# A change to a kernel

A Trainium2 kernel in Tile for eight cores. Each change is traced through the code before it is run; then its result is given, and at the end why.

## The inputs

From the reference program:

~~~python
D_MODEL = 1024
BATCH = 1
SEQ = 1024
DEPTH = 1
GRID_W = 64
CTX_LEN = 256
D_MIX = D_MODEL
D_SGU = D_MIX // 2
SGU_HEADS = 4
SGU_HEAD_DIM = D_SGU // SGU_HEADS
CHUNK = 128
D_LRU = D_MIX - D_SGU
LRU_HEADS = 8
LRU_HEAD_DIM = D_LRU // LRU_HEADS
CONV_W = 4
CONV_PAD = (1, 2)
RG_C = 8.0
N_EXPERTS = 16
EC_FACTOR = 2
D_EXPERT = 2048
N_MOD = 6
D_IN = 2 * D_SGU + 2 * D_LRU
EPS = 1e-6
kernel_name = "hybrid_sgu_rglru_ecmoe_dit"
_drawn_inputs = setup_float32
def setup_float32(seed: int = 0) -> dict:
    key = jax.random.key(0)
    ks = jax.random.split(key, 32)
    f32 = jnp.float32
    def nrm(k, shape, scale):
        return jax.random.normal(k, shape, f32) * scale
    a0 = jax.random.uniform(ks[20], (DEPTH, 2, D_LRU), f32, 0.9, 0.999)
    p = a0 ** (1.0 / RG_C)
    rg_lam = jnp.log(p) - jnp.log1p(-p)
    return {
        "x": nrm(ks[0], (BATCH, SEQ, D_MODEL), 1.0),
        "c": nrm(ks[1], (BATCH, D_MODEL), 1.0),
        "ctx": nrm(ks[2], (BATCH, CTX_LEN, D_MODEL), 1.0),
        "c_ctx": nrm(ks[3], (D_MODEL,), 1.0),
        "w_mod": nrm(ks[4], (DEPTH, D_MODEL, N_MOD * D_MODEL), 0.5 * D_MODEL ** -0.5),
        "b_mod": nrm(ks[5], (DEPTH, N_MOD * D_MODEL), 0.02),
        "norm1_g": 1.0 + nrm(ks[6], (DEPTH, D_MODEL), 0.02),
        "norm2_g": 1.0 + nrm(ks[7], (DEPTH, D_MODEL), 0.02),
        "w_in": nrm(ks[8], (DEPTH, D_MODEL, D_IN), D_MODEL ** -0.5),
        "sgu_g": 1.0 + nrm(ks[9], (DEPTH, D_SGU), 0.02),
        "sgu_w": nrm(ks[10], (DEPTH, SGU_HEADS, CHUNK, CHUNK), CHUNK ** -0.5),
        "sgu_b": 1.0 + nrm(ks[11], (DEPTH, SGU_HEADS, CHUNK), 0.02),
        "conv_w": nrm(ks[12], (DEPTH, CONV_W, D_LRU), CONV_W ** -0.5),
        "conv_b": nrm(ks[13], (DEPTH, D_LRU), 0.02),
        "rg_wa": nrm(ks[14], (DEPTH, 2, LRU_HEADS, LRU_HEAD_DIM, LRU_HEAD_DIM), LRU_HEAD_DIM ** -0.5),
        "rg_ba": nrm(ks[15], (DEPTH, 2, D_LRU), 0.02),
        "rg_wi": nrm(ks[16], (DEPTH, 2, LRU_HEADS, LRU_HEAD_DIM, LRU_HEAD_DIM), LRU_HEAD_DIM ** -0.5),
        "rg_bi": nrm(ks[17], (DEPTH, 2, D_LRU), 0.02),
        "rg_lam": rg_lam,
        "w_out": nrm(ks[18], (DEPTH, D_MIX, D_MODEL), D_MIX ** -0.5),
        "w_router": nrm(ks[19], (DEPTH, D_MODEL, N_EXPERTS), D_MODEL ** -0.5),
        "w1": nrm(ks[21], (DEPTH, N_EXPERTS, D_MODEL, D_EXPERT), D_MODEL ** -0.5),
        "w3": nrm(ks[22], (DEPTH, N_EXPERTS, D_MODEL, D_EXPERT), D_MODEL ** -0.5),
        "w2": nrm(ks[23], (DEPTH, N_EXPERTS, D_EXPERT, D_MODEL), D_EXPERT ** -0.5),
        "final_g": 1.0 + nrm(ks[24], (D_MODEL,), 0.02),
    }
def setup_float32(seed=0):
    import zlib
    import numpy as np
    out = dict(_drawn_inputs(seed))
    spreads = {}
    factors = {'norm1_g': 4.958,
     'norm2_g': 8.0,
     'sgu_g': 8.0,
     'sgu_b': 8.0,
     'rg_ba': 8.0,
     'rg_bi': 8.0,
     'final_g': 2.839}
    for name, (base, spread) in spreads.items():
        noise = np.random.default_rng([zlib.crc32(name.encode()), seed]).standard_normal(out[name].shape)
        drawn = base * np.exp(spread * noise) if base else spread * noise
        out[name] = __import__('jax').numpy.asarray(drawn.astype(out[name].dtype))
    for name, factor in factors.items():
        out[name] = (out[name] * factor).astype(out[name].dtype)
    return out
def setup_inputs():
    return {k: jnp.asarray(v).astype(jnp.bfloat16) for k, v in setup_float32(0).items()}
~~~

## The kernel

This version passes the check below.

~~~python
import ml_dtypes
import numpy as np
from concourse import bass, mybir
from concourse.replica_groups import get_cc_xor_peer_info
BF = mybir.dt.bfloat16
F32 = mybir.dt.float32
AF = mybir.ActivationFunctionType
ALU = mybir.AluOpType
AX = mybir.AxisListType
MESH = ("core_a", "core_b", "hbm")
RG = [list(range(8))]
EPS = 1e-6
NSLOT = 10
NLATE = 4
def input_shard_spec():
    return {
        "x": (None, MESH, None),
        "c": (None, MESH),
        "c_ctx": (MESH,),
        "w_mod": (None, MESH, None),
        "w1": (None, MESH, None, None),
        "w3": (None, MESH, None, None),
        "w2": (None, MESH, None, None),
    }
def _static_table():
    i = np.arange(128)
    ident = np.eye(128)
    iota = np.broadcast_to(i[None, :], (128, 128))
    later = -(i[None, :] <= i[:, None]).astype(np.float32)
    ones = np.ones((128, 128))
    return np.concatenate([ident, iota, later, ones], axis=1).astype(ml_dtypes.bfloat16)
def _core_table():
    t = np.zeros((8, 128, 68), np.float32)
    for r in range(8):
        t[r, :, 2 * r] = 1.0
        t[r, :, 16 + 2 * r + 1] = 1.0
        t[r, :, 32 + 7 + r] = 1.0
        t[r, :, 48 + 14 - r] = 1.0
        t[r, :, 64] = 0.0 if r == 0 else 1.0
        t[r, :, 65] = 0.0 if r == 7 else 1.0
    return t
def kernel(tc, ins, outs):
    nc = tc.nc
    out = outs[0]
    sync_dep = mybir.DependencyInfo(mybir.DependencyClass.Sync, mybir.DependencyReason.DATA)
    V, S, G, T = nc.vector, nc.scalar, nc.gpsimd, nc.tensor
    stat_d = nc.inline_tensor(_static_table(), name="stat_tab")
    core_d = nc.inline_tensor(_core_table(), name="core_tab")
    pid = nc.sync.partition_id()
    wpool_cm = tc.sbuf_pool(name="wts", bufs=1)
    wpool = wpool_cm.__enter__()
    cpool_cm = tc.sbuf_pool(name="keep", bufs=1)
    cp = cpool_cm.__enter__()
    ps_cm = tc.psum_pool(name="ps", bufs=6)
    pp = ps_cm.__enter__()
    def ps(shape=(128, 512), dt=F32):
        return pp.tile(list(shape), dt, name="ps", tag="ps", bufs=6)
    def acc(shape=(128, 512), dt=F32):
        return pp.tile(list(shape), dt, name="acc", tag="acc", bufs=2)
    def keep_warm(p, n, w=512):
        for _ in range(n):
            T.matmul(p[:, 0:w], lhsT=stat[:, 0:128], rhs=stat[:, 0:w], start=True, stop=True, skip_group_check=True)
    mix_cm = tc.sbuf_pool(name="mix", bufs=1)
    mp = mix_cm.__enter__()
    issued = []
    def wdma(o, i):
        d = nc.sync.dma_start(out=o, in_=i)
        if len(issued) >= 4:
            tc.add_manual_dep(d.ins, issued[-4].ins.name, sync_dep, reason="stream depth")
        issued.append(d)
    ms = tc.manual_schedule(engines={mybir.EngineType.PE, mybir.EngineType.Activation, mybir.EngineType.DVE, mybir.EngineType.Pool})
    ms.__enter__()
    t2 = dict(tag="t2", bufs=8)
    f5 = dict(tag="f5", bufs=6)
    hd = [slice(0, 4), slice(4, 8)]
    m1a = mp.tile([128, 8, 32], F32, name="m1a")
    m2a = mp.tile([128, 8, 32], F32, name="m2a")
    sall = mp.tile([128, 8, 32], F32, name="sall")
    h2a = cp.tile([128, 8, 1024], BF, name="h2a")
    ac = cp.tile([128, 8, 2], F32, name="ac")
    col = tc.collective(replica_groups=RG, shared_outs=[m1a[:], m2a[:], sall[:], h2a[:], ac[:]], sems=5)
    cc = col.__enter__()
    eps_t = cp.tile([128, 2], F32, name="eps_t")
    V.memset(eps_t[:], EPS)
    half = cp.tile([128, 1], F32, name="half")
    V.memset(half[:], -0.5)
    ss = mp.tile([128, 2], F32, name="ss")
    V.memset(ss[:], 1.0)
    bd = mp.tile([128, 2, 8, 128], BF, name="bd")
    V.memset(bd[:], 0.0)
    AAH = mp.tile([128, 2, 8, 16], F32, name="AAH")
    Z = mp.tile([128, 8, 160], F32, name="Z")
    V.memset(Z[:], 0.0)
    Xp = mp.tile([128, 4, 169], BF, name="Xp")
    V.memset(Xp[:], 0.0)
    wm = mp.tile([128, 2048], BF, name="wm", tag="t4", bufs=1)
    warm = cp.tile([128, 2], F32, name="warm")
    S.activation(warm[:], eps_t[:], AF.Tanh)
    cc2 = mp.tile([128, 2], BF, name="cc2")
    nc.sync.dma_start(out=cc2[:, 0:1], in_=ins["c"].rearrange("o p -> p o"))
    nc.sync.dma_start(out=cc2[:, 1:2], in_=ins["c_ctx"].rearrange("(p o) -> p o", o=1))
    xt = mp.tile([128, 1024], BF, name="xt")
    nc.sync.dma_start(out=xt[:], in_=ins["x"][0])
    nc.sync.dma_start(out=wm[:], in_=ins["w_mod"][0, :, 0:2048])
    stat = cp.tile([128, 512], BF, name="stat")
    nc.gpsimd.dma_start(out=stat[:], in_=stat_d[:, :])
    vec = mp.tile([112, 128], BF, name="vec")
    row = 0
    rows = {}
    for nm, n in (("b_mod", 48), ("norm1_g", 8), ("rg_lam", 8), ("conv_w", 16), ("rg_ba", 8), ("rg_bi", 8),
                  ("conv_b", 4), ("norm2_g", 8), ("sgu_g", 4)):
        src = ins[nm][0].flatten() if len(ins[nm].shape) > 2 else ins[nm][0]
        q = nc.sync if row < 80 else nc.gpsimd
        q.dma_start(out=vec[row:row + n, :], in_=src.rearrange("(n p) -> n p", p=128))
        rows[nm] = row
        row += n
    ct = mp.tile([35, 1024], BF, name="ct")
    ctx = ins["ctx"][0]
    nc.sync.dma_start(out=ct[1:33, :], in_=ctx[bass.ds(pid * 32, 32), :])
    nc.sync.dma_start(out=ct[0:1, :], in_=ctx[bass.ds((pid * 32 + 255) % 256, 1), :])
    nc.sync.dma_start(out=ct[33:35, :], in_=ctx[bass.ds((pid * 32 + 32) % 256, 2), :])
    ctab = cp.tile([128, 68], F32, name="ctab")
    nc.sync.dma_start(out=ctab[:], in_=core_d[bass.ds(pid, 1), :, :].rearrange("o p f -> p (o f)"))
    ident = stat[:, 0:128]
    iota = stat[:, 128:256]
    later = stat[:, 256:384]
    onesb = stat[:, 384:512]
    win = {}
    win_src = ins["w_in"][0].rearrange("(k p) f -> p k f", p=128)
    def load_win(c0):
        win[c0] = wpool.tile([128, 8, 512], BF, name="wch", tag="wch", bufs=NSLOT)
        for k in range(0, 8, 2):
            wdma(win[c0][:, k:k + 2, :], win_src[:, k:k + 2, c0:c0 + 512])
    load_win(1024)
    th = mp.tile([128, 2], F32, name="th")
    S.activation(th[:], cc2[:], AF.Tanh, scale=0.5)
    sil = mp.tile([128, 2], F32, name="sil")
    V.scalar_tensor_tensor(out=sil[:], in0=th[:], scalar=1.0, in1=cc2[:], op0=ALU.add, op1=ALU.mult)
    sil4 = mp.tile([128, 2, 2], BF, name="sil4")
    V.tensor_scalar(out=sil4[:, 0, :], in0=sil[:], scalar1=0.5, scalar2=None, op0=ALU.mult)
    V.scalar_tensor_tensor(out=sil4[:, 1, :], in0=sil[:], scalar=0.5, in1=sil4[:, 0, :], op0=ALU.mult, op1=ALU.subtract)
    junk = mp.tile([128, 1024], BF, name="junk", **t2)
    cn = mp.tile([35, 1024], BF, name="cn", **t2)
    xT = mp.tile([128, 8, 128], BF, name="xT", **t2)
    rs = mp.tile([128, 2], F32, name="rs")
    S.activation(junk[:], xt[:], AF.Square, accum_out=ss[:, 0:1])
    V.tensor_scalar(out=ss[:, 0:1], in0=ss[:, 0:1], scalar1=1.0 / 1024, scalar2=EPS, op0=ALU.mult, op1=ALU.add)
    G.tensor_tensor(out=rs[:, 0:1], in0=ss[:, 0:1], in1=half[:], op=ALU.pow)
    S.activation(junk[0:35, :], ct[:], AF.Square, accum_out=ss[0:35, 1:2])
    m1ps = ps((128, 16, 2, 2))
    for b in range(16):
        T.matmul(m1ps[:, b], lhsT=wm[:, 128 * b:128 * b + 128], rhs=sil4[:].rearrange("p a b -> p (a b)"), start=True, stop=True)
    m1 = mp.tile([128, 16, 2], F32, name="m1")
    def bcast(dst, src, k):
        cc.remote_dma_broadcast_einops(dst, src, remote_sem=cc.sems[k], repeat="R p f -> S p R f")
        cc.wait_inc(cc.sems[k], 16, acquire=[dst])
    identf = cp.tile([128, 128], F32, name="identf")
    G.tensor_copy(identf[:], ident)
    dg = mp.tile([128, 2, 128], BF, name="dg")
    V.tensor_scalar(out=dg[:, 0, :], in0=ident, scalar1=rs[:, 0:1], scalar2=None, op0=ALU.mult)
    V.scalar_tensor_tensor(out=dg[:, 1, :], in0=ident, scalar=rs[:, 0:1], in1=dg[:, 0, :], op0=ALU.mult, op1=ALU.subtract)
    V.tensor_copy(m1[:], m1ps[:, :, 0, :])
    m1_done = V.tensor_tensor(out=m1[:], in0=m1[:], in1=m1ps[:, :, 1, :], op=ALU.add)
    bcast(m1a[:], m1[:].rearrange("p a b -> p (a b)"), 0)
    first = True
    for gi, nm in enumerate(("rg_wa", "rg_wi")):
        for par in range(2):
            src = ins[nm][0].rearrange("d (j two) i o -> two i (d j) o", two=2)[par]
            dd = nc.sync.dma_start(out=bd[64 * par:64 * par + 64, gi, :, 64 * par:64 * par + 64], in_=src)
            if first:
                tc.add_manual_dep(dd.ins, m1_done.ins.name, sync_dep, reason="exchange first")
            first = False
    wm2 = wpool.tile([128, 4096], BF, name="wch", tag="wch", bufs=NSLOT)
    for k in range(4):
        wdma(wm2[:, 1024 * k:1024 * k + 1024], ins["w_mod"][0, :, 2048 + 1024 * k:3072 + 1024 * k])
    load_win(512)
    sw = mp.tile([128, 4, 128], BF, name="sw")
    nc.sync.dma_start(out=sw[:], in_=ins["sgu_w"][0].rearrange("h p q -> p h q"))
    load_win(1536)
    load_win(0)
    sb_b = mp.tile([128, 512], BF, name="sb_b")
    nc.sync.dma_start(out=sb_b[:], in_=ins["sgu_b"][0].flatten().partition_broadcast(128))
    wr = mp.tile([128, 8, 16], BF, name="wr")
    nc.sync.dma_start(out=wr[:], in_=ins["w_router"][0].rearrange("(k p) e -> p k e", p=128))
    wout = [wpool.tile([128, 4, 1024], BF, name="wch", tag="wch", bufs=NSLOT) for _ in range(2)]
    wout_src = ins["w_out"][0].rearrange("(k p) f -> p k f", p=128)
    for k in range(8):
        wdma(wout[k // 4][:, k % 4, :], wout_src[:, k, :])
    fg = cp.tile([128, 1024], BF, name="fg")
    nc.sync.dma_start(out=fg[:], in_=ins["final_g"][:].partition_broadcast(128))
    order = []
    for e in range(2):
        order += [(nm, e, g) for g in range(4) for nm in ("w1", "w3")] + [("w2", e, g) for g in range(4)]
    chunks = {}
    def load_chunk(key, pool, tag, bufs):
        nm, e, g = key
        src = ins[nm][0, e].rearrange("(k p) f -> p k f", p=128)
        if nm == "w2":
            t = pool.tile([128, 4, 1024], BF, name=tag, tag=tag, bufs=bufs)
            for k in range(4):
                wdma(t[:, k, :], src[:, 4 * g + k, :])
        else:
            t = pool.tile([128, 8, 512], BF, name=tag, tag=tag, bufs=bufs)
            for k in range(0, 8, 2):
                wdma(t[:, k:k + 2, :], src[:, k:k + 2, 512 * g:512 * g + 512])
        chunks[key] = t
    vps = ps((128, 112), BF)
    T.transpose(vps[:], vec[:], ident[0:112, 0:112])
    cv = cp.tile([128, 112], F32, name="cv")
    V.tensor_copy(cv[:], vps[:])
    def vcol(nm, i, n=1):
        return cv[:, rows[nm] + i:rows[nm] + i + n]
    pxs = [ps((128, n, 128)) for n in (4, 3, 1)]
    px = [pxs[0][:, b] for b in range(4)] + [pxs[1][:, b] for b in range(3)] + [pxs[2][:, 0]]
    pc = ps((128, 8, 36), BF)
    for b in range(8):
        for q in range(2):
            T.matmul(px[b], lhsT=xt[:, 128 * b:128 * b + 128], rhs=dg[:, q, :], start=q == 0, stop=q == 1)
    V.tensor_scalar(out=ss[:, 1:2], in0=ss[:, 1:2], scalar1=1.0 / 1024, scalar2=EPS, op0=ALU.mult, op1=ALU.add)
    G.tensor_tensor(out=rs[:, 1:2], in0=ss[:, 1:2], in1=half[:], op=ALU.pow)
    kk = mp.tile([128, 8], F32, name="kk")
    S.activation(kk[:], vcol("rg_lam", 0, 8), AF.Softplus, scale=-1.0)
    S.activation(warm[:, 0:1], kk[:, 0:1], AF.Tanh)
    cwd = mp.tile([128, 16, 128], BF, name="cwd", tag="c4", bufs=1)
    for i in range(8, 16):
        G.tensor_scalar(out=cwd[:, i, :], in0=ident, scalar1=vcol("conv_w", i), scalar2=None, op0=ALU.mult)
    V.tensor_scalar(out=cn[:], in0=ct[:], scalar1=rs[0:35, 1:2], scalar2=None, op0=ALU.mult)
    for b in range(8):
        T.transpose(pc[:, b, 0:35], cn[:, 128 * b:128 * b + 128], ident[0:35, 0:35])
    msum = mp.tile([128, 16, 2], F32, name="msum")
    V.tensor_reduce(out=msum[:].rearrange("p a b -> p (a b)"), in_=m1a[:].rearrange("p r c -> p c r"), axis=AX.X, op=ALU.add)
    V.tensor_tensor(out=msum[:], in0=msum[:], in1=vcol("b_mod", 0, 16).unsqueeze(2).to_broadcast([128, 16, 2]), op=ALU.add)
    g1s = mp.tile([128, 8, 2], F32, name="g1s")
    V.scalar_tensor_tensor(out=g1s[:], in0=msum[:, 8:16, :], scalar=1.0, in1=vcol("norm1_g", 0, 8).unsqueeze(2).to_broadcast([128, 8, 2]), op0=ALU.add, op1=ALU.mult)
    hT = mp.tile([128, 8, 163], BF, name="hT")
    hc = mp.tile([128, 8, 35], F32, name="hc", **t2)
    V.tensor_tensor(out=hc[:], in0=pc[:, :, 0:35], in1=g1s[:, :, 1:2].to_broadcast([128, 8, 35]), op=ALU.mult)
    V.tensor_tensor(out=hT[:, :, 128:163], in0=hc[:], in1=msum[:, 0:8, 1:2].to_broadcast([128, 8, 35]), op=ALU.add)
    V.tensor_scalar(out=hT[:, :, 128:129], in0=hT[:, :, 128:129], scalar1=ctab[:, 64:65], scalar2=None, op0=ALU.mult)
    V.tensor_scalar(out=hT[:, :, 161:163], in0=hT[:, :, 161:163], scalar1=ctab[:, 65:66], scalar2=None, op0=ALU.mult)
    for b in (0, 1, 2, 3, 7):
        S.activation(hT[:, b, 0:128], px[b], AF.Identity, bias=msum[:, b, 0:1], scale=g1s[:, b, 0:1])
    for b in (4, 5, 6):
        V.tensor_scalar(out=hT[:, b, 0:128], in0=px[b], scalar1=g1s[:, b, 0:1], scalar2=msum[:, b, 0:1], op0=ALU.mult, op1=ALU.add)
    def taps(js):
        for j in js:
            for i in (j, 4 + j):
                V.tensor_scalar(out=cwd[:, i, :], in0=ident, scalar1=vcol("conv_w", i), scalar2=None, op0=ALU.mult)
    taps([0])
    V.tensor_scalar(out=kk[:], in0=kk[:], scalar1=-4.0, scalar2=None, op0=ALU.mult)
    C = mp.tile([128, 4, 160], F32, name="C")
    Cb = mp.tile([128, 4, 160], BF, name="Cb")
    def proj(j):
        p = ps((128, 163))
        for k in range(8):
            T.matmul(p[:], lhsT=win[1024][:, k, 128 * j:128 * j + 128], rhs=hT[:, k, :], start=k == 0, stop=k == 7)
        xv = Xp[:, j, 0:134].rearrange("p (a b) -> p a b", a=2)[:, :, 1:65]
        if j % 2:
            S.copy(xv, p[:, 0:128].rearrange("p (a b) -> p a b", a=2))
            S.copy(Xp[:, j, 134:169], p[:, 128:163])
        else:
            V.tensor_copy(xv, p[:, 0:128].rearrange("p (a b) -> p a b", a=2))
            V.tensor_copy(Xp[:, j, 134:169], p[:, 128:163])
    def conv(j):
        p = ps((128, 168))
        for w in range(4):
            T.matmul(p[:, 0:166], lhsT=cwd[:, 4 * w + j, :], rhs=Xp[:, j, w:w + 166], start=w == 0, stop=w == 3)
        cx, pv = C[:, j, 0:128].rearrange("p (a b) -> p a b", a=2), p[:, 0:134].rearrange("p (a b) -> p a b", a=2)[:, :, 0:64]
        if j % 2:
            V.tensor_scalar(out=cx, in0=pv, scalar1=vcol("conv_b", j), scalar2=None, op0=ALU.add)
            V.tensor_scalar(out=C[:, j, 128:160], in0=p[:, 134:166], scalar1=vcol("conv_b", j), scalar2=None, op0=ALU.add)
        else:
            S.activation(cx, pv, AF.Identity, bias=vcol("conv_b", j))
            S.activation(C[:, j, 128:160], p[:, 134:166], AF.Identity, bias=vcol("conv_b", j))
        V.tensor_copy(Cb[:, j], C[:, j])
    proj(0)
    taps([1, 2, 3])
    proj(1)
    conv(0)
    proj(2)
    conv(1)
    proj(3)
    conv(2)
    conv(3)
    thr = mp.tile([128, 8, 160], F32, name="thr", **f5)
    thi = mp.tile([128, 8, 160], F32, name="thi", **f5)
    def gate_mm(gi, d, dst):
        for h in range(2):
            p = ps((128, 2, 160))
            for jj in range(2):
                j = 2 * h + jj
                dj = 4 * d + j
                b = rows["rg_ba"] + 8 * gi + dj
                T.matmul(p[:, jj], lhsT=vec[:], rhs=ident[0:112, b:b + 1].to_broadcast([112, 160]), start=jj == 0, stop=False, skip_group_check=True)
                T.matmul(p[:, jj], lhsT=bd[:, gi, dj, :], rhs=Cb[:, j, :], start=False, stop=True, skip_group_check=True)
            S.activation(dst[:, 4 * d + 2 * h:4 * d + 2 * h + 2], p[:], AF.Tanh, scale=0.5)
    Y = mp.tile([128, 8, 160], F32, name="Y", **f5)
    A = mp.tile([128, 8, 160], F32, name="A", **f5)
    tt = mp.tile([128, 8, 160], F32, name="tt", **f5)
    A2 = mp.tile([128, 8, 160], F32, name="A2", **f5)
    CH = mp.tile([128, 2, 8, 160], F32, name="CH")
    smry = mp.tile([128, 2, 2, 8], F32, name="smry")
    def fl(t, d):
        v = t[:, 4 * d:4 * d + 4, :].rearrange("p j t -> p (j t)")
        return v if d == 0 else v[:, ::-1]
    def step_y(d):
        V.scalar_tensor_tensor(out=Y[:, hd[d]], in0=thr[:, hd[d]], scalar=1.0, in1=kk[:, hd[d]].unsqueeze(2).to_broadcast([128, 4, 160]), op0=ALU.add, op1=ALU.mult)
    gate_mm(0, 0, thr)
    step_y(0)
    gate_mm(0, 1, thr)
    step_y(1)
    p2 = ps((128, 32, 2))
    for b in range(32):
        T.matmul(p2[:, b], lhsT=wm2[:, 128 * b:128 * b + 128], rhs=sil4[:, :, 0], start=True, stop=True)
    m2 = mp.tile([128, 32], F32, name="m2")
    V.tensor_copy(m2[:], p2[:, :, 0])
    V.tensor_tensor(out=m2[:], in0=m2[:], in1=p2[:, :, 1], op=ALU.add)
    bcast(m2a[:], m2[:], 2)
    def product(d):
        V.tensor_tensor_scan(out=fl(CH[:, 0], d), data0=fl(A, d), data1=fl(Z, d), initial=0.0, op0=ALU.mult, op1=ALU.add)
    for d in range(2):
        S.activation(A[:, hd[d]], Y[:, hd[d]], AF.Exp)
        if d == 0:
            S.activation(A2[:, hd[d]], Y[:, hd[d]], AF.Exp, scale=2.0)
        else:
            G.tensor_tensor(out=A2[:, hd[d]], in0=A[:, hd[d]], in1=A[:, hd[d]], op=ALU.mult)
        S.activation(tt[:, hd[d]], Y[:, hd[d]], AF.Tanh, scale=-1.0)
        for cl in ((0, 128), (127, 159))[d]:
            G.tensor_copy(Z[:, hd[d], cl], A[:, hd[d], cl])
            G.memset(A[:, hd[d], cl:cl + 1], 0.0)
    for d in range(2):
        product(d)
        V.scalar_tensor_tensor(out=A2[:, hd[d]], in0=A2[:, hd[d]], scalar=1.0, in1=tt[:, hd[d]], op0=ALU.add, op1=ALU.mult)
    for d in range(2):
        gate_mm(1, d, thi)
        V.scalar_tensor_tensor(out=thi[:, hd[d]], in0=thi[:, hd[d]], scalar=1.0, in1=C[:], op0=ALU.add, op1=ALU.mult)
    for d in range(2):
        S.activation(tt[:, hd[d]], A2[:, hd[d]], AF.Sqrt)
    vp = acc()
    for k in range(8):
        T.matmul(vp[:], lhsT=hT[:, k, 0:128], rhs=win[512][:, k, :], start=k == 0, stop=k == 7)
    gxp = acc((128, 4, 128))
    for j in range(4):
        for k in range(8):
            T.matmul(gxp[:, j], lhsT=win[1536][:, k, 128 * j:128 * j + 128], rhs=hT[:, k, 0:128], start=k == 0, stop=k == 7)
    gup = ps((128, 4, 128))
    for j in range(4):
        for k in range(8):
            T.matmul(gup[:, j], lhsT=win[0][:, k, 128 * j:128 * j + 128], rhs=hT[:, k, 0:128], start=k == 0, stop=k == 7)
    for d in range(2):
        V.scalar_tensor_tensor(out=thi[:, hd[d]], in0=thi[:, hd[d]], scalar=0.5, in1=tt[:, hd[d]], op0=ALU.mult, op1=ALU.mult)
        V.tensor_tensor_scan(out=fl(CH[:, 1], d), data0=fl(A, d), data1=fl(thi, d), initial=0.0, op0=ALU.mult, op1=ALU.add)
    md = cp.tile([128, 32], F32, name="md")
    wrg = mp.tile([128, 8, 16], F32, name="wrg")
    m2t = wrg[:].rearrange("p (a b) e -> p a (b e)", a=4)
    G.tensor_tensor(out=m2t, in0=m2a[:, 0:4], in1=m2a[:, 4:8], op=ALU.add)
    G.tensor_tensor(out=m2t[:, 0:2], in0=m2t[:, 0:2], in1=m2t[:, 2:4], op=ALU.add)
    G.tensor_tensor(out=m2t[:, 0], in0=m2t[:, 0], in1=m2t[:, 1], op=ALU.add)
    G.tensor_tensor(out=md[:], in0=m2t[:, 0], in1=vcol("b_mod", 16, 32), op=ALU.add)
    G2 = cp.tile([128, 8], F32, name="G2")
    G.tensor_tensor(out=G2[:], in0=md[:, 16:24], in1=vcol("norm2_g", 0, 8), op=ALU.mult)
    G.tensor_tensor(out=G2[:], in0=G2[:], in1=vcol("norm2_g", 0, 8), op=ALU.add)
    wrf = mp.tile([128, 8, 16], F32, name="wrf")
    G.tensor_copy(wrf[:], wr[:])
    G.tensor_tensor(out=wrg[:], in0=wrf[:], in1=G2[:].unsqueeze(2).to_broadcast([128, 8, 16]), op=ALU.mult)
    plc = ps((128, 16))
    for b in range(8):
        T.matmul(plc[:], lhsT=md[:, 8 + b:9 + b].to_broadcast([128, 128]), rhs=wrf[:, b], start=b == 0, stop=b == 7)
    lc = mp.tile([128, 16], F32, name="lc")
    pg = [ps((128, 4, 128)) for _ in range(2)]
    for hb in range(2):
        for b in range(4):
            T.transpose(pg[hb][:, b], md[:, 24 + 4 * hb + b:25 + 4 * hb + b].to_broadcast([128, 128]), identf[:])
    gv = mp.tile([128, 512], F32, name="gv", **t2)
    gv2 = mp.tile([128, 512], F32, name="gv2", **t2)
    gxT = mp.tile([128, 4, 128], F32, name="gxT", **t2)
    guT = mp.tile([128, 4, 128], F32, name="guT", **t2)
    vss = mp.tile([128, 4], F32, name="vss")
    vrs = mp.tile([128, 4], F32, name="vrs")
    mixT = mp.tile([128, 8, 128], BF, name="mixT")
    GC = mp.tile([128, 8, 128], F32, name="GC", tag="t4", bufs=1)
    swT = mp.tile([128, 4, 128], BF, name="swT")
    vn = mp.tile([128, 4, 128], BF, name="vn")
    sT = mp.tile([128, 4, 128], F32, name="sT", **t2)
    G0 = mp.tile([128, 4, 128], F32, name="G0", **t2)
    G0b = mp.tile([128, 4, 128], BF, name="G0b", **t2)
    g2r = cp.tile([128, 1024], F32, name="g2r")
    S.activation(gv[:], vp[:], AF.Gelu_apprx_tanh)
    S.activation(gxT[:], gxp[:], AF.Gelu_apprx_tanh)
    S.activation(guT[:], gup[:], AF.Gelu_apprx_tanh)
    for h in range(4):
        S.activation(gv2[:, 128 * h:128 * h + 128], gv[:, 128 * h:128 * h + 128], AF.Square, accum_out=vss[:, h:h + 1])
    G.tensor_tensor(out=GC[:, hd[0]], in0=CH[:, 0, hd[0], 0:128], in1=gxT[:], op=ALU.mult)
    G.tensor_scalar(out=vss[:], in0=vss[:], scalar1=1.0 / 128, scalar2=EPS, op0=ALU.mult, op1=ALU.add)
    G.tensor_tensor(out=vrs[:], in0=vss[:], in1=half[:].to_broadcast([128, 4]), op=ALU.pow)
    for d in range(2):
        for q, cl in enumerate(((159, 127), (128, 0))[d]):
            V.tensor_copy(smry[:, :, q, hd[d]], CH[:, :, hd[d], cl])
    bcast(sall[:], smry[:].rearrange("p a q b -> p (a q b)"), 1)
    G.tensor_tensor(out=GC[:, hd[1]], in0=CH[:, 0, hd[1], 0:128], in1=gxT[:], op=ALU.mult)
    S.copy(lc[:], plc[:])
    pw = ps((128, 4, 128), BF)
    for h in range(4):
        T.transpose(pw[:, h], sw[:, h], ident)
    S.copy(swT[:], pw[:])
    pxT = ps((128, 8, 128), BF)
    for b in range(8):
        T.transpose(pxT[:, b], xt[:, 128 * b:128 * b + 128], ident)
    for hb in range(2):
        S.copy(g2r[:, 512 * hb:512 * hb + 512], pg[hb][:].rearrange("p a b -> p (a b)"))
    S.copy(xT[:], pxT[:])
    S.activation(warm[:, 1:2], xT[:, 0, 0:1], AF.Exp, scale=0.0)
    V.tensor_tensor(out=vn[:], in0=gv[:].rearrange("p (h c) -> p h c", h=4), in1=vrs[:].unsqueeze(2).to_broadcast([128, 4, 128]), op=ALU.mult)
    V.tensor_tensor(out=G0[:], in0=CH[:, 1, 0:4, 0:128], in1=CH[:, 1, 4:8, 0:128], op=ALU.add)
    V.tensor_tensor(out=G0b[:], in0=G0[:], in1=gxT[:], op=ALU.mult)
    keep_warm(ps(), 6)
    sp_ = ps((128, 4, 128))
    for h in range(4):
        T.matmul(sp_[:, h], lhsT=vn[:, h], rhs=swT[:, h], start=True, stop=True)
    for h in range(4):
        V.scalar_tensor_tensor(out=sT[:, h], in0=sp_[:, h], scalar=vcol("sgu_g", h), in1=sb_b[:, 128 * h:128 * h + 128], op0=ALU.mult, op1=ALU.add)
        if h % 2:
            G.tensor_tensor(out=mixT[:, h - 1:h + 1], in0=sT[:, h - 1:h + 1], in1=guT[:, h - 1:h + 1], op=ALU.mult)
    keep_warm(ps(), 2)
    yps = [acc((128, 4, 128)) for _ in range(2)]
    def out_proj(w, k, rhs, first=False, last=False):
        for b in range(8):
            T.matmul(yps[b // 4][:, b % 4], lhsT=w[:, k, 128 * b:128 * b + 128], rhs=rhs, start=first and b % 4 == 0, stop=last, skip_group_check=True)
    for k in range(4):
        out_proj(wout[1], k, G0b[:, k], first=k == 0)
    for k in range(4):
        out_proj(wout[0], k, mixT[:, k])
    sv = sall[:].rearrange("p r (h q dj) -> p r h q dj", h=2, q=2)
    for ah in range(2):
        for d in range(2):
            src = sv[:, :, ah, :, 4 * d:4 * d + 4]
            if d:
                src = src[:, ::-1]
            V.tensor_copy(AAH[:, ah, 4 * d:4 * d + 4, :].rearrange("p j (q r) -> p j q r", q=2), src.rearrange("p r q j -> p j q r"))
        if ah == 0:
            V.memset(AAH[:, 0, :, 0:1], 0.0)
    stt_ = mp.tile([128, 8, 16], F32, name="stt_")
    V.tensor_tensor_scan(out=stt_[:].rearrange("p a b -> p (a b)"), data0=AAH[:, 0].rearrange("p a b -> p (a b)"), data1=AAH[:, 1].rearrange("p a b -> p (a b)"), initial=0.0, op0=ALU.mult, op1=ALU.add)
    V.tensor_tensor(out=stt_[:].rearrange("p (d j) s -> p d j s", d=2), in0=stt_[:].rearrange("p (d j) s -> p d j s", d=2), in1=ctab[:, 32:64].rearrange("p (d s) -> p d s", d=2).unsqueeze(2).to_broadcast([128, 2, 4, 16]), op=ALU.mult)
    carry = mp.tile([128, 8], F32, name="carry")
    V.tensor_reduce(out=carry[:], in_=stt_[:], axis=AX.X, op=ALU.add)
    lt = mp.tile([128, 4, 128], F32, name="lt", tag="c4", bufs=1)
    for j in range(4):
        S.activation(lt[:, j], GC[:, j], AF.Copy, scale=carry[:, j:j + 1])
        V.scalar_tensor_tensor(out=mixT[:, 4 + j], in0=GC[:, 4 + j], scalar=carry[:, 4 + j:5 + j], in1=lt[:, j], op0=ALU.mult, op1=ALU.add)
    x1T = mp.tile([128, 8, 128], F32, name="x1T", **f5)
    sq = mp.tile([128, 8, 128], BF, name="sq", **t2)
    for k in range(4):
        out_proj(wout[1], k, mixT[:, 4 + k], last=k == 3)
    sp2 = ps((128, 1))
    lg = ps((128, 16))
    for b in range(8):
        V.scalar_tensor_tensor(out=x1T[:, b], in0=yps[b // 4][:, b % 4], scalar=md[:, b:b + 1], in1=xT[:, b], op0=ALU.mult, op1=ALU.add)
        S.activation(sq[:, b], x1T[:, b], AF.Square)
        T.matmul(lg[:], lhsT=x1T[:, b], rhs=wrg[:, b], start=b == 0, stop=b == 7)
    for b in range(8):
        T.matmul(sp2[:], lhsT=sq[:, b], rhs=onesb[:, 0:1], start=b == 0, stop=b == 7)
    s2 = mp.tile([128, 1], F32, name="s2")
    V.tensor_scalar(out=s2[:], in0=sp2[:], scalar1=1.0 / 1024, scalar2=EPS, op0=ALU.mult, op1=ALU.add)
    r2 = mp.tile([128, 1], F32, name="r2")
    G.tensor_tensor(out=r2[:], in0=s2[:], in1=half[:], op=ALU.pow)
    lgs = mp.tile([128, 16], F32, name="lgs")
    V.scalar_tensor_tensor(out=lgs[:], in0=lg[:], scalar=r2[:], in1=lc[:], op0=ALU.mult, op1=ALU.add)
    mx = mp.tile([128, 1], F32, name="mx")
    V.tensor_reduce(out=mx[:], in_=lgs[:], axis=AX.X, op=ALU.max, negate=True)
    ex = mp.tile([128, 16], F32, name="ex")
    sm = mp.tile([128, 1], F32, name="sm")
    S.activation(ex[:], lgs[:], AF.Exp, bias=mx[:], accum_out=sm[:])
    V.reciprocal(sm[:], sm[:])
    aff = mp.tile([128, 8, 2], F32, name="aff")
    V.tensor_scalar(out=aff[:].rearrange("p r e -> p (r e)"), in0=ex[:], scalar1=sm[:], scalar2=None, op0=ALU.mult)
    cc.remote_dma_broadcast_einops(ac[:], aff[:], remote_sem=cc.sems[3], rearrange="R p S f -> S p R f")
    cc.wait_inc(cc.sems[3], 16, acquire=[ac[:]])
    h2 = mp.tile([128, 2, 512], BF, name="h2", **t2)
    x1 = cp.tile([128, 2, 512], F32, name="x1")
    pr = [ps((128, 4, 128)) for _ in range(2)]
    for hb in range(2):
        for b in range(4):
            T.transpose(pr[hb][:, b], x1T[:, 4 * hb + b], identf[:])
        S.activation(h2[:, hb], pr[hb][:].rearrange("p a b -> p (a b)"), AF.Copy, scale=r2[:])
    bcast(h2a[:], h2[:].rearrange("p a b -> p (a b)"), 4)
    col.__exit__(None, None, None)
    for hb in range(2):
        V.tensor_copy(x1[:, hb], pr[hb][:].rearrange("p a b -> p (a b)"))
    for key in order[:NSLOT]:
        load_chunk(key, wpool, "wch", NSLOT)
    mix_cm.__exit__(None, None, None)
    late_cm = tc.sbuf_pool(name="late", bufs=1, reuse_waits="tile")
    lp = late_cm.__enter__()
    for key in order[NSLOT:NSLOT + NLATE]:
        load_chunk(key, lp, "wl", NLATE)
    for key in order[NSLOT + NLATE:20]:
        load_chunk(key, wpool, "wch", NSLOT)
    part = [wpool.tile([128, 8, 512], BF, name="wch", tag="wch", bufs=NSLOT) for _ in range(2)]
    recv = [wpool.tile([128, 8, 512], BF, name="wch", tag="wch", bufs=NSLOT) for _ in range(2)]
    for key in order[20:]:
        load_chunk(key, lp, "wl", NLATE)
    P = lp.tile([128, 2, 8, 128], BF, name="P")
    PT = lp.tile([128, 2, 8, 128], BF, name="PT")
    hid = {e: lp.tile([128, 16, 128], BF, name=f"hid{e}") for e in range(2)}
    xe = {e: lp.tile([128, 8, 128], BF, name=f"xe{e}") for e in range(2)}
    ye = {e: lp.tile([128, 1024], BF, name=f"ye{e}") for e in range(2)}
    achl = lp.tile([128, 8, 2, 2], BF, name="achl")
    V.tensor_copy(achl[:, :, :, 0], ac[:])
    V.tensor_tensor(out=achl[:, :, :, 1], in0=ac[:], in1=achl[:, :, :, 0], op=ALU.subtract)
    rowb = lp.tile([128, 2, 1024], F32, name="rowb")
    pe_rows = {}
    def rows_of(e):
        pe_rows[e] = [ps((128, 4, 128)) for _ in range(2)]
        for hb in range(2):
            for b in range(4):
                T.transpose(pe_rows[e][hb][:, b], ac[:, 4 * hb + b, e:e + 1].to_broadcast([128, 128]), identf[:])
    def rows_out(e):
        for hb in range(2):
            o = rowb[:, e, 512 * hb:512 * hb + 512]
            p = pe_rows[e][hb][:].rearrange("p a b -> p (a b)")
            if hb and e == 0:
                V.tensor_copy(o, p)
            else:
                S.copy(o, p)
    rank = lp.tile([128, 2, 8], F32, name="rank")
    jk = lp.tile([128, 1024], BF, name="jk")
    gate = lp.tile([128, 2], F32, name="gate")
    rp = {}
    cmps = {}
    behind = lp.tile([128, 2, 8], F32, name="behind")
    V.memset(behind[:], 0.0)
    def compare(e, ks):
        for k in ks:
            a = ac[:, k, e:e + 1]
            cmp_ = lp.tile([128, 1024], BF, name="cmp", tag="cmp", bufs=4)
            m = 128 * k + 128
            tie = lp.tile([128, 128], BF, name="tie", tag="tie", bufs=4)
            V.tensor_scalar(out=cmp_[:, m - 128:1024], in0=rowb[:, e, m - 128:1024], scalar1=a, scalar2=None, op0=ALU.is_le)
            if k < 4:
                G.tensor_scalar(out=tie[:], in0=rowb[:, e, m - 128:m], scalar1=a, scalar2=None, op0=ALU.is_equal)
                G.tensor_tensor(out=tie[:], in0=tie[:], in1=later, op=ALU.mult)
            else:
                V.scalar_tensor_tensor(out=tie[:], in0=rowb[:, e, m - 128:m], scalar=a, in1=later, op0=ALU.is_equal, op1=ALU.mult)
            if k < 7:
                S.activation(jk[:, m:1024], cmp_[:, m:1024], AF.Copy, scale=-1.0, bias=1.0, accum_out=behind[:, e, k:k + 1])
            cmps[e, k] = cmp_, tie
    def count(e, ks):
        if e not in rp:
            rp[e] = acc((128, 8))
        for k in ks:
            cmp_, tie = cmps[e, k]
            for i in range(k, 8):
                T.matmul(rp[e][:, i:i + 1], lhsT=cmp_[:, 128 * i:128 * i + 128], rhs=onesb[:, 0:1], start=k == 0 and i == 0, stop=False, skip_group_check=True)
            T.matmul(rp[e][:, k:k + 1], lhsT=tie[:], rhs=onesb[:, 0:1], start=False, stop=k == 7, skip_group_check=True)
    def select(e):
        V.tensor_tensor(out=rank[:, e], in0=rp[e][:], in1=behind[:, e], op=ALU.add)
        for i in range(8):
            V.tensor_scalar(out=P[:, e, i], in0=iota, scalar1=rank[:, e, i:i + 1], scalar2=None, op0=ALU.is_equal)
    def gather(e):
        p = [ps((128, 4, 128)) for _ in range(2)]
        for i0 in range(2):
            for d in range(8):
                pd = p[d % 2][:, d // 2]
                for i in range(4 * i0, 4 * i0 + 4):
                    T.matmul(pd, lhsT=h2a[:, i, 128 * d:128 * d + 128], rhs=P[:, e, i], start=i == 0 and d < 2, stop=i == 7, skip_group_check=True)
                if i0 == 0:
                    continue
                if d % 2:
                    V.tensor_scalar(out=xe[e][:, d], in0=pd, scalar1=G2[:, d:d + 1], scalar2=md[:, 8 + d:9 + d], op0=ALU.mult, op1=ALU.add)
                else:
                    S.activation(xe[e][:, d], pd, AF.Identity, scale=G2[:, d:d + 1], bias=md[:, 8 + d:9 + d])
    def gates(e):
        p = ps((128, 2))
        for i in range(8):
            T.matmul(p[:], lhsT=P[:, e, i], rhs=achl[:, i, e], start=i == 0, stop=i == 7)
        V.tensor_reduce(out=gate[:, e:e + 1], in_=p[:], axis=AX.X, op=ALU.add)
        p = ps((128, 8, 128), BF)
        for i in range(8):
            T.transpose(p[:, i], P[:, e, i], ident)
        S.copy(PT[:, e], p[:])
    def ffn13(e, g):
        p1 = ps((128, 4, 128))
        p3 = ps((128, 4, 128))
        for pt, nm in ((p1, "w1"), (p3, "w3")):
            w = chunks[nm, e, g]
            for f in range(4):
                for k in range(8):
                    T.matmul(pt[:, f], lhsT=w[:, k, 128 * f:128 * f + 128], rhs=xe[e][:, k], start=k == 0, stop=k == 7)
        sg = lp.tile([128, 4, 128], F32, name="sg", tag="sg", bufs=2)
        S.activation(sg[:], p1[:], AF.Silu)
        V.tensor_tensor(out=hid[e][:, 4 * g:4 * g + 4], in0=sg[:], in1=p3[:], op=ALU.mult)
    def ffn2(e, c0, c1):
        yp = ps((128, c1 - c0))
        for k in range(16):
            w = chunks["w2", e, k // 4]
            T.matmul(yp[:], lhsT=hid[e][:, k], rhs=w[:, k % 4, c0:c1], start=k == 0, stop=k == 15)
        V.scalar_tensor_tensor(out=ye[e][:, c0:c1], in0=yp[:], scalar=gate[:, e:e + 1], in1=g2r[:, c0:c1], op0=ALU.mult, op1=ALU.mult)
    def scatter(e, c0, c1, dst, sem):
        src = part[c0 // 512][:, :, c0 % 512:c0 % 512 + c1 - c0]
        for i in range(8):
            p = ps((128, c1 - c0))
            T.matmul(p[:], lhsT=PT[:, e, i], rhs=ye[e][:, c0:c1], start=True, stop=True)
            if i % 2:
                V.tensor_copy(src[:, i], p[:])
            else:
                S.copy(src[:, i], p[:])
        c2.remote_dma_broadcast_einops(dst, src, remote_sem=c2.sems[sem], rearrange="R p S f -> S p R f")
        c2.wait_inc(c2.sems[sem], 16, acquire=[dst])
    wp = ps()
    keep_warm(wp, 5)
    rows_of(0)
    rows_out(0)
    rows_of(1)
    for k in range(8):
        compare(0, [k])
        count(0, [k])
        keep_warm(wp, 1)
    select(0)
    gather(0)
    rows_out(1)
    compare(1, range(0, 4))
    ffn13(0, 0)
    gates(0)
    count(1, range(0, 4))
    compare(1, range(4, 8))
    ffn13(0, 1)
    count(1, range(4, 8))
    select(1)
    ffn13(0, 2)
    ffn13(0, 3)
    gather(1)
    gates(1)
    ffn2(0, 0, 512)
    ffn2(0, 512, 1024)
    ob = lp.tile([128, 2, 512], BF, name="ob")
    xah = lp.tile([128, 2, 512], BF, name="xah")
    xal = lp.tile([128, 2, 512], BF, name="xal")
    xs = lp.tile([128, 512], F32, name="xs")
    xg = lp.tile([128, 1024], F32, name="xg")
    pieces = [(0, 512), (512, 768), (768, 1024)]
    with tc.collective(replica_groups=RG, shared_outs=[recv[0][:], recv[1][:], h2a[:]], sems=13) as c2:
        ffn13(1, 0)
        scatter(0, 0, 512, recv[0][:], 0)
        scatter(0, 512, 1024, recv[1][:], 1)
        ffn13(1, 1)
        for i in range(8):
            G.tensor_tensor(out=x1[:, 0], in0=x1[:, 0], in1=recv[0][:, i], op=ALU.add)
        ffn13(1, 2)
        for q in range(2):
            cs = slice(256 * q, 256 * q + 256)
            V.tensor_reduce(out=xs[:, cs], in_=recv[1][:, :, cs].rearrange("p r c -> p c r"), axis=AX.X, op=ALU.add)
            if q == 0:
                ffn13(1, 3)
        V.tensor_tensor(out=x1[:, 1], in0=x1[:, 1], in1=xs[:], op=ALU.add)
        for hb in (1, 0):
            S.copy(xah[:, hb], x1[:, hb])
            V.tensor_tensor(out=xal[:, hb], in0=x1[:, hb], in1=xah[:, hb], op=ALU.subtract)
        tot = [acc() for _ in range(2)]
        ffn2(1, *pieces[0])
        ffn2(1, *pieces[1])
        scatter(1, *pieces[0], h2a[:, :, 0:512], 2)
        ffn2(1, *pieces[2])
        scatter(1, *pieces[1], h2a[:, :, 512:768], 3)
        scatter(1, *pieces[2], h2a[:, :, 768:1024], 4)
        for hb in range(2):
            T.matmul(tot[hb][:], lhsT=ident, rhs=xah[:, hb], start=True, stop=False, skip_group_check=True)
            T.matmul(tot[hb][:], lhsT=ident, rhs=xal[:, hb], start=False, stop=False, skip_group_check=True)
        fs = lp.tile([128, 4], F32, name="fs")
        V.memset(fs[:, 3:4], EPS)
        f1 = lp.tile([128, 1], F32, name="f1")
        for q, (c0, c1) in enumerate(pieces):
            t = tot[c0 // 512][:, c0 % 512:c0 % 512 + c1 - c0]
            for i in range(8):
                T.matmul(t, lhsT=ident, rhs=h2a[:, i, c0:c1], start=False, stop=i == 7, skip_group_check=True)
            S.activation(jk[:, c0:c1], t, AF.Square, scale=1.0 / 32, accum_out=fs[:, q:q + 1])
            if q == 2:
                V.tensor_reduce(out=f1[:], in_=fs[:], axis=AX.X, op=ALU.add)
            V.tensor_tensor(out=xg[:, c0:c1], in0=t, in1=fg[:, c0:c1], op=ALU.mult)
        f2 = lp.tile([128, 1], F32, name="f2")
        G.tensor_tensor(out=f2[:], in0=f1[:], in1=half[:], op=ALU.pow)
        V.tensor_scalar(out=ob[:, 0], in0=xg[:, 0:512], scalar1=f2[:], scalar2=None, op0=ALU.mult)
        S.activation(ob[:, 1], xg[:, 512:1024], AF.Copy, scale=f2[:])
        for arm in tc.SwitchCoreId([mybir.EngineType.Pool], n=128):
            r = arm.logical % 8
            peers = [get_cc_xor_peer_info(arm.logical - r + q, q, node_id_4=arm.node_id_4) for q in range(8)]
            for hb in range(2):
                c2.remote_dma(recv[hb][:, r], ob[:, hb], remote_sem=c2.sems[5 + 4 * hb + r // 2], pid=peers[r].peer_pid, routing_id=peers[r].peer_routing_id, dma_engine_mask=peers[r].peer_dma_mask)
            if r == 0:
                for hb in range(2):
                    for q in range(4):
                        n = sum(peers[z].peer_dma_mask.bit_count() for z in (2 * q, 2 * q + 1))
                        c2.wait_inc(c2.sems[5 + 4 * hb + q], n, acquire=[recv[hb][:, 2 * q:2 * q + 2]])
    ms.__exit__(None, None, None)
    ov = out[0].rearrange("(r p) d -> p r d", p=128)
    for hb in range(2):
        for q in range(4):
            (nc.sync if q % 2 else nc.scalar).dma_start(out=ov[:, 2 * q:2 * q + 2, 512 * hb:512 * hb + 512], in_=recv[hb][:, 2 * q:2 * q + 2])
    late_cm.__exit__(None, None, None)
    ps_cm.__exit__(None, None, None)
    cpool_cm.__exit__(None, None, None)
    wpool_cm.__exit__(None, None, None)
~~~

## The check

Each version is built for the chip and then run in the instruction-level simulator with its race detector on. The run must end, and the outputs must be finite and agree with the reference within bounds. A version can fail by a data race, a semaphore race, a deadlock, NaN or inf, wrong values, a read of memory that it has not written, or a refusal by the build. The simulator fills memory that was never written with NaN and refuses most reads of bytes that still belong to an earlier tile. Tile gives a tile its slot at its first write; tiles of one tag take their slots in the order in which the code first writes them, while other ready work may be reordered; a deadlock over slots is found when the kernel is built. The race detector takes semaphore waits and drains, with what follows from them, as order. Queue order serves between TensorE's matmuls and transposes, except in the row-tile case below; on another engine it does not order a compute instruction's write after an earlier compute instruction's read, whatever the distance. It also counts as data races, when nothing orders them, two engines on one PSUM bank and 32-partition quadrant, reads included; two matmuls from different row tiles of one tiling mode into one bank and quadrant; and two Pool instructions in which different Q7 cores both read or both write the same 16 partitions, the cores being counted from each operand's start partition. A wait on an engine's compute instruction covers its earlier compute instructions. Most reads of SBUF or PSUM bytes last written under another tensor's name are refused, padding included.

## Change 1, to the kernel above

~~~diff
--- before.py
+++ after.py
@@ -508,7 +508,7 @@
     achl = lp.tile([128, 8, 2, 2], BF, name="achl")
     V.tensor_copy(achl[:, :, :, 0], ac[:])
     V.tensor_tensor(out=achl[:, :, :, 1], in0=ac[:], in1=achl[:, :, :, 0], op=ALU.subtract)
-    rowb = lp.tile([128, 2, 1024], F32, name="rowb")
+    rowb = lp.tile([128, 2, 1024], F32, name="rowb", tag="rb", bufs=1)
     pe_rows = {}
     def rows_of(e):
         pe_rows[e] = [ps((128, 4, 128)) for _ in range(2)]
@@ -596,7 +596,11 @@
             w = chunks["w2", e, k // 4]
             T.matmul(yp[:], lhsT=hid[e][:, k], rhs=w[:, k % 4, c0:c1], start=k == 0, stop=k == 15)
         V.scalar_tensor_tensor(out=ye[e][:, c0:c1], in0=yp[:], scalar=gate[:, e:e + 1], in1=g2r[:, c0:c1], op0=ALU.mult, op1=ALU.mult)
-    def scatter(e, c0, c1, dst, sem):
+    def send(c0, c1, dst, sem):
+        src = part[c0 // 512][:, :, c0 % 512:c0 % 512 + c1 - c0]
+        c2.remote_dma_broadcast_einops(dst, src, remote_sem=c2.sems[sem], rearrange="R p S f -> S p R f")
+        c2.wait_inc(c2.sems[sem], 16, acquire=[dst])
+    def scatter(e, c0, c1):
         src = part[c0 // 512][:, :, c0 % 512:c0 % 512 + c1 - c0]
         for i in range(8):
             p = ps((128, c1 - c0))
@@ -605,8 +609,6 @@
                 V.tensor_copy(src[:, i], p[:])
             else:
                 S.copy(src[:, i], p[:])
-        c2.remote_dma_broadcast_einops(dst, src, remote_sem=c2.sems[sem], rearrange="R p S f -> S p R f")
-        c2.wait_inc(c2.sems[sem], 16, acquire=[dst])
     wp = ps()
     keep_warm(wp, 5)
     rows_of(0)
@@ -638,41 +640,55 @@
     xal = lp.tile([128, 2, 512], BF, name="xal")
     xs = lp.tile([128, 512], F32, name="xs")
     xg = lp.tile([128, 1024], F32, name="xg")
+    fin = lp.tile([128, 8, 512], BF, name="fin", tag="rb", bufs=1)
+    G.memset(fin[:], 0.0)
+    rows_in = [recv[0], fin]
     pieces = [(0, 512), (512, 768), (768, 1024)]
-    with tc.collective(replica_groups=RG, shared_outs=[recv[0][:], recv[1][:], h2a[:]], sems=13) as c2:
+    with tc.collective(replica_groups=RG, shared_outs=[recv[0][:], recv[1][:], fin[:], h2a[:]], sems=13) as c2:
         ffn13(1, 0)
-        scatter(0, 0, 512, recv[0][:], 0)
-        scatter(0, 512, 1024, recv[1][:], 1)
-        ffn13(1, 1)
+        scatter(0, 0, 512)
+        send(0, 512, recv[0][:], 0)
+        scatter(0, 512, 1024)
+        for q in range(2):
+            ffn13(1, 1 + q)
+            cs = slice(256 * q, 256 * q + 256)
+            V.tensor_reduce(out=xs[:, cs], in_=recv[0][:, :, cs].rearrange("p r c -> p c r"), axis=AX.X, op=ALU.add)
+        hold = lp.tile([128, 1], F32, name="hold")
+        hh = G.memset(hold[:], 0.0)
+        tc.add_manual_dep(hh.ins, issued[-4].ins.name, sync_dep, reason="weights first")
+        send(512, 1024, recv[1][:], 1)
+        ffn13(1, 3)
+        V.tensor_tensor(out=x1[:, 0], in0=x1[:, 0], in1=xs[:], op=ALU.add)
         for i in range(8):
-            G.tensor_tensor(out=x1[:, 0], in0=x1[:, 0], in1=recv[0][:, i], op=ALU.add)
-        ffn13(1, 2)
-        for q in range(2):
-            cs = slice(256 * q, 256 * q + 256)
-            V.tensor_reduce(out=xs[:, cs], in_=recv[1][:, :, cs].rearrange("p r c -> p c r"), axis=AX.X, op=ALU.add)
-            if q == 0:
-                ffn13(1, 3)
-        V.tensor_tensor(out=x1[:, 1], in0=x1[:, 1], in1=xs[:], op=ALU.add)
-        for hb in (1, 0):
+            G.tensor_tensor(out=x1[:, 1], in0=x1[:, 1], in1=recv[1][:, i], op=ALU.add)
+        def split(hb):
             S.copy(xah[:, hb], x1[:, hb])
             V.tensor_tensor(out=xal[:, hb], in0=x1[:, hb], in1=xah[:, hb], op=ALU.subtract)
+        split(0)
         tot = [acc() for _ in range(2)]
         ffn2(1, *pieces[0])
         ffn2(1, *pieces[1])
-        scatter(1, *pieces[0], h2a[:, :, 0:512], 2)
+        scatter(1, *pieces[0])
+        send(*pieces[0], h2a[:, :, 0:512], 2)
         ffn2(1, *pieces[2])
-        scatter(1, *pieces[1], h2a[:, :, 512:768], 3)
-        scatter(1, *pieces[2], h2a[:, :, 768:1024], 4)
-        for hb in range(2):
+        scatter(1, *pieces[1])
+        send(*pieces[1], h2a[:, :, 512:768], 3)
+        scatter(1, *pieces[2])
+        send(*pieces[2], h2a[:, :, 768:1024], 4)
+        split(1)
+        def old_rows(hb):
             T.matmul(tot[hb][:], lhsT=ident, rhs=xah[:, hb], start=True, stop=False, skip_group_check=True)
             T.matmul(tot[hb][:], lhsT=ident, rhs=xal[:, hb], start=False, stop=False, skip_group_check=True)
         fs = lp.tile([128, 4], F32, name="fs")
         V.memset(fs[:, 3:4], EPS)
         f1 = lp.tile([128, 1], F32, name="f1")
+        old_rows(0)
         for q, (c0, c1) in enumerate(pieces):
             t = tot[c0 // 512][:, c0 % 512:c0 % 512 + c1 - c0]
             for i in range(8):
                 T.matmul(t, lhsT=ident, rhs=h2a[:, i, c0:c1], start=False, stop=i == 7, skip_group_check=True)
+            if q == 0:
+                old_rows(1)
             S.activation(jk[:, c0:c1], t, AF.Square, scale=1.0 / 32, accum_out=fs[:, q:q + 1])
             if q == 2:
                 V.tensor_reduce(out=f1[:], in_=fs[:], axis=AX.X, op=ALU.add)
@@ -685,17 +701,17 @@
             r = arm.logical % 8
             peers = [get_cc_xor_peer_info(arm.logical - r + q, q, node_id_4=arm.node_id_4) for q in range(8)]
             for hb in range(2):
-                c2.remote_dma(recv[hb][:, r], ob[:, hb], remote_sem=c2.sems[5 + 4 * hb + r // 2], pid=peers[r].peer_pid, routing_id=peers[r].peer_routing_id, dma_engine_mask=peers[r].peer_dma_mask)
+                c2.remote_dma(rows_in[hb][:, r], ob[:, hb], remote_sem=c2.sems[5 + 4 * hb + r // 2], pid=peers[r].peer_pid, routing_id=peers[r].peer_routing_id, dma_engine_mask=peers[r].peer_dma_mask)
             if r == 0:
                 for hb in range(2):
                     for q in range(4):
                         n = sum(peers[z].peer_dma_mask.bit_count() for z in (2 * q, 2 * q + 1))
-                        c2.wait_inc(c2.sems[5 + 4 * hb + q], n, acquire=[recv[hb][:, 2 * q:2 * q + 2]])
+                        c2.wait_inc(c2.sems[5 + 4 * hb + q], n, acquire=[rows_in[hb][:, 2 * q:2 * q + 2]])
     ms.__exit__(None, None, None)
     ov = out[0].rearrange("(r p) d -> p r d", p=128)
     for hb in range(2):
         for q in range(4):
-            (nc.sync if q % 2 else nc.scalar).dma_start(out=ov[:, 2 * q:2 * q + 2, 512 * hb:512 * hb + 512], in_=recv[hb][:, 2 * q:2 * q + 2])
+            (nc.sync if q % 2 else nc.scalar).dma_start(out=ov[:, 2 * q:2 * q + 2, 512 * hb:512 * hb + 512], in_=rows_in[hb][:, 2 * q:2 * q + 2])
     late_cm.__exit__(None, None, None)
     ps_cm.__exit__(None, None, None)
     cpool_cm.__exit__(None, None, None)
~~~

### Trace

1. The diff, hunk by hunk.
 - `rowb` moves to tag `"rb"`, `bufs=1`: 2·1024·4 = 8192 bytes per partition.
 - `scatter` is split. `scatter(e, c0, c1)` fills `part`; `send` does the broadcast and `wait_inc`.
 - `fin` [128,8,512] BF joins tag `"rb"`, is zeroed by `G.memset`, and enters `rows_in` and `shared_outs`.
 - Collective body: DVE now reduces `recv[0]` into `xs` and adds it to `x1[:, 0]`; Pool now adds `recv[1]` into `x1[:, 1]`. A `hold` memset carries a manual dependency on `issued[-4]`, and `send(512, 1024, ...)` follows it.
 - `split(0)` stays before the second expert's output, while `split(1)` and `old_rows(1)` come later.
 - The final `remote_dma`, waits and output DMAs use `rows_in`, so half 1 lands in `fin` instead of `recv[1]`.

2. Slot of tag `"rb"`. `fin` takes 8·512·2 = 8192 bytes, equal to `rowb`. The first writes are `rows_out(0)` for `rowb` and `G.memset(fin[:], 0.0)` for `fin`, in that order. Does any read of `rowb` come after the memset? The readers all sit in `compare`, whose last call is `compare(1, range(4, 8))`, before `select(1)`. The release can be met by work already issued, so no slot cycle forms.

3. Are Pool's own reads of `rowb` ordered before its memset, given that Pool queue order does not order a write after a read? The last Pool read is the tie of (1, 3). PE reads that tie in `count(1, range(0, 4))` after waiting on Pool. Tag `tie` has 4 slots, so DVE's tie for (1, 7) reuses the slot of (1, 3) and waits on PE. The memset waits on DVE's last `rowb` read. The chain Pool → PE → DVE → Pool closes this. Both accesses start at partition 0, so each Q7 core stays on its own partitions.

4. Can a peer write `fin` before this core's memset, or while `rowb` is alive? `fin[:]` is in `shared_outs` and is written locally before `tc.collective(...)` is entered. Entry already has to protect `recv`: its slots held expert-0 weights, and the first broadcast into it has no earlier message from the receiver. The same mechanism covers `fin`. Peers also write `fin` only after receiving this core's sends on semaphores 2 to 4, issued on Pool after the memset. The order holds.

5. Final overwrite of `recv[0]`. Its reader is now DVE's `V.tensor_reduce(out=xs[:, cs], in_=recv[0]...`, for q = 0 (columns 0:256) and q = 1 (256:512). A peer's final DMA needs `ob`, which needs `h2a`, which needs this core's `send(*pieces[0], ..., 2)`. That send reads `part[0]`, whose odd rows DVE copies after both reduces. Pool's wait on those copies covers the reduces, since a wait on an engine's compute instruction covers its earlier compute instructions.

6. What of `recv[1]`, now read by Pool, while `split(1)` follows all the sends? Before, the S copy's wait on Pool's adds came ahead of the sends; that wait has moved. A final write into `recv[1]` would then lack an order after Pool's reads. But `rows_in = [recv[0], fin]` sends half 1 to `fin`, so nothing writes `recv[1]` after semaphore 1. The removed order protects no remaining access.

7. The `hold` dependency. `order[20:]` is the four w2 chunks of expert 1, four DMAs each, so `issued[-4]` is the first DMA of g = 3. That chunk takes the `wl` slot of `order[13]`, which is w3 of expert 1, g = 0. Its reader is `ffn13(1, 0)`, earlier on PE. Do that DMA's predecessors need Pool? Chunks 14 to 19 wait for six expert-0 w1/w3 slots, and 20 to 22 for w2 g2, w2 g3 and w1 g0 of `ffn13(1, 0)`. All are PE reads traced before `hold`, and none depends on `send(512, 1024, ...)`. Stream depth only points backwards. There is no cycle on one core.

8. Across cores: Pool does send 0, wait 0, hold, send 1, wait 1, adds, send 2. Every core issues send k before wait k, and send 1 depends only on local loads and on wait 0. The DVE reduces need wait 0 alone. Each `wait_inc` of 16 still matches one broadcast per semaphore, and the indices stay 0 to 4 and 5 to 12, within `sems=13`.

9. Reuse of `part`. `scatter(0, 512, 1024)` fills `part[1]` and send 1 reads it later; its next writers are `scatter(1, *pieces[1])` and `pieces[2]`, traced after send 1. The source read is a tracked access in program order, so the overwrite waits for it. `part[0]` keeps its earlier arrangement of send 0, then `scatter(1, *pieces[0])`.

10. Values. `recv[0]` holds columns 0:512 and `x1[:, 0]` the same columns; `recv[1]` and `x1[:, 1]` hold 512:1024. `xs` is fully written by q = 0 and 1 before the add. `split(0)` follows that add, and `split(1)` follows Pool's eight adds. `old_rows(1)` precedes the first h2a matmul into `tot[1]`, at q = 1.

11. PSUM. `tot[0]` and `tot[1]` are separate banks under tag `acc`. `old_rows(1)` writes `tot[1]` while ACT may read `tot[0]`, so no bank is shared. Its `start=True` clears bits only in its own bank, which the Trainium skill's PSUM page gives as the zero region. The pieces at 512:768 and 768:1024 then accumulate with start False, after ident·xah and ident·xal.

12. New operands. Pool memsets and adds touch SBUF only. `fin[:, r]` is [128,512] BF, the same shape as `ob[:, hb]`. The output DMAs read `fin` after `wait_inc` acquires it; peers write all eight rows. `hold` adds one small tile and is never read, like `warm`. Space growth is a few bytes.

13. Weighing. No fault survives. The riskiest new access is the peers' write into `fin` over old `rowb` bytes; it is closed by the memset before `shared_outs=[recv[0][:], recv[1][:], fin[:], h2a[:]]` together with steps 3 and 4. The late `split(1)` is safe because half 1 leaves `recv[1]`. The forecast is that the version passes, with a small doubt about the unseen internals of the collective's entry.

Verdict before the run: it passes the check (chance of passing: 85 in 100).

### Result

The version passed the check.

## Why change 1 passed

A near version read memory that it had not written, or went out of bounds:

~~~text
concourse.bass_interp.WorkerFailure: Worker process crashed during simulation: 2 (exit code 1), 3 (exit code 1), 4 (exit code 1), 5 (exit code 1), 6 (exit code 1), 7 (exit code 1), 8 (exit code 1)
Worker 2 raised RuntimeError: Attempt to read data for sbuf tensor fin_1773 (id: 181) accessed memory that's potentially conflicting with
- rowb_1030 (line 511, id: 135)
(The other workers' errors are in this exception's `raised`, and on stderr.)
~~~

From that version to this one:

~~~diff
--- before.py
+++ after.py
@@ -642,4 +642,5 @@
     xg = lp.tile([128, 1024], F32, name="xg")
     fin = lp.tile([128, 8, 512], BF, name="fin", tag="rb", bufs=1)
+    G.memset(fin[:], 0.0)
     rows_in = [recv[0], fin]
     pieces = [(0, 512), (512, 768), (768, 1024)]
~~~

The weak spot is `fin` on the cores that receive nothing. The sender in arm `r` addresses `peers[r]`, the partner of core `arm.logical` under XOR with `r`, which is core 0 of the group. All eight row blocks therefore land on core 0 only, and only `if r == 0:` announces counts.

Yet every core runs the output DMAs from `rows_in[hb]`. On the other seven cores `rows_in[0]` still holds the broadcast of `send(0, 512, recv[0][:], 0)`, while `fin` gets no remote rows.

`G.memset(fin[:], 0.0)` is the only thing there that puts bytes under `fin`'s name into the slot `rowb` used. The rule is the check's: most reads of bytes last written under another tensor's name are refused.

The near version differs by that line alone. Workers 2 to 8 crashed and worker 1 did not, which fits core 0 being the only receiver. Worker 2's message names a read of `fin_1773` against `rowb_1030`; the reading instruction is not named, but the output DMAs are the only reads of `fin` in the printed code.

In the kernel before the change, half 1 landed in `recv[1]`, which the broadcast on semaphore 1 had filled on every core. The memset itself is ordered after `rowb`'s readers through the `tie` slots and Tile's release of the `rb` slot.

On a chip. No chip run of this version is shown, and a pass in the simulator leaves that open.

The trace in hindsight. The forecast was right. Steps 2 and 3 decided it in part, and step 13 named the memset, but for peers' writes, not for the reads on cores that receive nothing.

Step 12 is false: "peers write all eight rows" holds on core 0 only; on the other seven no peer writes `fin`.

Step 8 is false: Pool does not perform "wait 0" or "wait 1". Here `wait_inc` only declares a count, DVE's reduces and Pool's adds wait for it, and send 1 does not depend "on wait 0".

Step 4 rested in part on a guess about collective entry; the pass settles that doubt for the simulator.

To carry over. When a gather's destination moves to a new tile in a reused slot, check each core that reads it, including those no peer writes to, for a write under the tile's own name.
